# A change to a kernel

A Trainium2 kernel in raw Bass. Each change is traced through the code before it is run; then its result is given, and at the end why.

## The inputs

From the reference program:

~~~python
D_MODEL = 2048
BATCH = 1
SEQ = 256
DEPTH = 1
MEM_LEN = 256
MEM_HEADS = 4
MEM_HEAD_DIM = D_MODEL // MEM_HEADS
BLOCK_Q = 128
SB_HEADS = 8
SB_HEAD_DIM = D_MODEL // 16
SB_WIDTH = SB_HEADS * SB_HEAD_DIM
DIFF_HEADS = 8
DIFF_V_DIM = D_MODEL // 16
DIFF_QK_DIM = DIFF_V_DIM // 2
DIFF_Q_WIDTH = DIFF_HEADS * 2 * DIFF_QK_DIM
DIFF_WIDTH = DIFF_HEADS * DIFF_V_DIM
MIX_WIDTH = SB_WIDTH + DIFF_WIDTH
IN_SPLITS = (SB_WIDTH, SB_WIDTH, SB_WIDTH, DIFF_Q_WIDTH, DIFF_Q_WIDTH, DIFF_WIDTH)
IN_WIDTH = sum(IN_SPLITS)
ROPE_DIM = DIFF_QK_DIM // 4
ROPE_THETA = 500000.0
PEER_HEADS = 8
N_KEYS = 128
N_EXPERTS = N_KEYS * N_KEYS
PEER_TOPK = 16
PEER_QUERY_DIM = 256
PEER_HALF = PEER_QUERY_DIM // 2
PEER_TOKEN_BLOCK = 128
LN_EPS = 1e-5
RMS_EPS = 1e-6
DEEPNORM_ALPHA = (2 * DEPTH) ** 0.25
DEEPNORM_BETA = (8 * DEPTH) ** -0.25
kernel_name = "hybrid_stickbreak_diffattn_peer_deepnorm"
_drawn_inputs = setup_inputs
def setup_inputs(seed: int = 0) -> dict:
    key = jax.random.key(seed)
    ks = jax.random.split(key, 24)
    f32 = jnp.float32
    beta = DEEPNORM_BETA
    nrm = lambda k, shape: jax.random.normal(k, shape, dtype=f32)
    col_scale = jnp.concatenate([jnp.ones((2 * SB_WIDTH,), f32), beta * jnp.ones((SB_WIDTH,), f32),
                                 jnp.ones((2 * DIFF_Q_WIDTH,), f32), beta * jnp.ones((DIFF_WIDTH,), f32)])
    mkv_scale = jnp.concatenate([jnp.ones((D_MODEL,), f32), beta * jnp.ones((D_MODEL,), f32)])
    return {
        "x": nrm(ks[0], (BATCH, SEQ, D_MODEL)),
        "mem": nrm(ks[1], (BATCH, MEM_LEN, D_MODEL)),
        "w_in": nrm(ks[2], (DEPTH, D_MODEL, IN_WIDTH)) * (D_MODEL ** -0.5) * col_scale,
        "sb_norm_gain": 1.0 + 0.02 * nrm(ks[3], (DEPTH, SB_HEADS, SB_HEAD_DIM)),
        "df_lambda": 0.1 * nrm(ks[4], (DEPTH, 4, DIFF_QK_DIM)),
        "df_subln_gain": 1.0 + 0.02 * nrm(ks[5], (DEPTH, DIFF_V_DIM)),
        "w_o": nrm(ks[6], (DEPTH, MIX_WIDTH, D_MODEL)) * (MIX_WIDTH ** -0.5) * beta,
        "ln1_gain": 1.0 + 0.02 * nrm(ks[7], (DEPTH, D_MODEL)),
        "ln1_bias": 0.02 * nrm(ks[8], (DEPTH, D_MODEL)),
        "w_mq": nrm(ks[9], (DEPTH, D_MODEL, D_MODEL)) * (D_MODEL ** -0.5),
        "w_mkv": nrm(ks[10], (DEPTH, D_MODEL, 2 * D_MODEL)) * (D_MODEL ** -0.5) * mkv_scale,
        "w_mo": nrm(ks[11], (DEPTH, D_MODEL, D_MODEL)) * (D_MODEL ** -0.5) * beta,
        "ln2_gain": 1.0 + 0.02 * nrm(ks[12], (DEPTH, D_MODEL)),
        "ln2_bias": 0.02 * nrm(ks[13], (DEPTH, D_MODEL)),
        "w_pq": nrm(ks[14], (DEPTH, D_MODEL, PEER_HEADS * PEER_QUERY_DIM)) * (D_MODEL ** -0.5),
        "peer_sub_keys": nrm(ks[15], (DEPTH, 2, N_KEYS, PEER_HALF)) * (PEER_HALF ** -0.5),
        "peer_u": nrm(ks[16], (DEPTH, N_EXPERTS, D_MODEL)) * (D_MODEL ** -0.5),
        "peer_v": nrm(ks[17], (DEPTH, N_EXPERTS, D_MODEL)) * beta,
        "ln3_gain": 1.0 + 0.02 * nrm(ks[18], (DEPTH, D_MODEL)),
        "ln3_bias": 0.02 * nrm(ks[19], (DEPTH, D_MODEL)),
    }
def setup_inputs(seed=0):
    import zlib
    import numpy as np
    out = dict(_drawn_inputs(seed))
    spreads = {}
    factors = {'df_lambda': 3.234,
     'ln3_gain': 23.036,
     'ln3_bias': 23.541,
     'df_subln_gain': 2.676,
     'sb_norm_gain': 2.927}
    for name, (base, spread) in spreads.items():
        noise = np.random.default_rng([zlib.crc32(name.encode()), seed]).standard_normal(out[name].shape)
        drawn = base * np.exp(spread * noise) if base else spread * noise
        out[name] = __import__('jax').numpy.asarray(drawn.astype(out[name].dtype))
    for name, factor in factors.items():
        out[name] = (out[name] * factor).astype(out[name].dtype)
    return out
~~~

## The kernel

This version passes the check below. Parts that the changes do not touch are left out, as marked.

~~~python
import math
from collections import namedtuple
from contextlib import ExitStack
import concourse.bass as bass
from concourse import mybir
F32 = mybir.dt.float32
F32R = mybir.dt.float32r
U32 = mybir.dt.uint32
ALU = mybir.AluOpType
ACT = mybir.ActivationFunctionType
AX_X = mybir.AxisListType.X
P = 128
# ... lines 13 to 21 left out
        self.eng, self.sem, self.base, self.n = eng, sem, 0, 0
    def did(self, ins):
        ins.then_inc(self.sem, 1)
        self.n += 1
# ... lines 26 to 33 left out
def layer_program(nc, x, mem, w_in, sb_gain, df_lambda, df_gain, w_o, ln1_g, ln1_b, w_mq, w_mkv,
                  w_mo, ln2_g, ln2_b, w_pq, sub_keys, peer_u, peer_v, ln3_g, ln3_b, rope, out):
    D = x.shape[2]
    NT = x.shape[1] // P
    T = NT * P
    KB = D // P
    SK = 2
    NS = KB // SK
    NP = D // BANK
# ... lines 43 to 51 left out
    SB_SCALE, DF_SCALE, M_SCALE = DH ** -0.5, QD ** -0.5, (D // MH) ** -0.5
# ... lines 53 to 57 left out
    x2_dram = nc.dram_tensor("x2_scratch", (P, NT * D), F32, kind="Internal").ap()
    picked_dram = nc.dram_tensor("x2_picked_scratch", (16, D), F32, kind="Internal").ap()
    gates_by_one = gates_dram.rearrange("(e one) -> e one", one=1)
    gates_by_expert = gates_dram.rearrange("(e t) -> e t", t=T)
    with ExitStack() as ctx:
        def sb(name, cols, dt=F32):
            return ctx.enter_context(nc.sbuf_tensor(name, [P, cols], dt))
        def sem(name):
            return ctx.enter_context(nc.semaphore(name))
        RC = NT * D
# ... lines 68 to 76 left out
        HOME = {n: RING + s * RC for s, n in enumerate((2, 4, 6, 0, 1, 3, 5))}
# ... lines 78 to 87 left out
        before, neg_after, neg_ones = [masks[:, n * P:(n + 1) * P] for n in range(3)]
# ... lines 89 to 96 left out
        def mixed_rest(k):
            kind, b, hh = k // SBH, k % SBH // 2, k % 2
            c = kind * D + hh * SBW + b * T
# ... lines 100 to 105 left out
        sb_v, df_v = rows(r2)[:, :, 0:SBW], rows(r2)[:, :, SBW:D]
# ... lines 107 to 109 left out
        gain_b, bias_b = r4[:, 0:D], r4[:, D:2 * D]
# ... lines 111 to 136 left out
        HALF, QTR = D // 2, D // 4
        r5_parts = at("parts5", HOME[5], RC, F32R)
        v_raw = [r5[:, s * HALF:(s + 1) * HALF] for s in range(2)] + [r0[:, D + s * HALF:D + (s + 1) * HALF] for s in range(2)]
        v_hi, v_lo = [[parts_at] + [r5_parts[:, 2 * HALF + n * QTR:2 * HALF + (n + 1) * QTR]] +
                      [p3[:, (4 + 2 * s + n) * QTR:(5 + 2 * s + n) * QTR] for s in range(2)]
                      for n, parts_at in enumerate((mask_parts[:, 0:QTR], sbg_parts[:, SBW - QTR:SBW]))]
# ... lines 143 to 145 left out
        x2_back, y_out = rows(at("x2_back", 0, RC)), rows(at("y_out", RC, RC))
        ends = at("last_gain_bias", 2 * RC, 2 * D)
        gain3_b, bias3_b = ends[:, 0:D], ends[:, D:2 * D]
        lines = [r3[:, 0:D], ta[:, 0:D], ta[:, D:2 * D]]
        x2_lines, line_sum = r1[:, 0:D], r1[:, D:2 * D]
        HELD_V = 4
        FREE_V = NKEY - HELD_V
        held_v = at("held_v", 3 * RC, HELD_V * 2 * D, F32R)
# ... lines 154 to 163 left out
        def mixed_parts(q):
            return [(slice((2 * q + n) * T, (2 * q + n + 1) * T), 2 * (q % 2) + n) for n in range(2)]
# ... lines 166 to 216 left out
        row_sums, row_sum, neg_mean, square_sum = small[:, 65:69], small[:, 69:70], small[:, 70:71], small[:, 71:72]
        mvar = small[:, 113:117].rearrange("p (t c) -> p t c", t=NT)
        veps, rstd = small[:, 117:119], small[:, 119:121]
# ... lines 220 to 239 left out
        ss_ready, ms_ready, rms_ready, o_normed = sem("ss_ready"), sem("ms_ready"), sem("rms_ready"), sem("o_normed")
        do_ready, oT_ready, oT_hi, oT_copied = sem("do_ready"), sem("oT_ready"), sem("oT_hi"), sem("oT_copied")
        z_landed, gb_landed = sem("z_landed"), sem("gb_landed")
        var_ready, rstd_ready, x_ready = sem("var_ready"), sem("rstd_ready"), sem("x_ready")
        cs_ready, cmax_ready, cp_ready, cn_ready = sem("cs_ready"), sem("cmax_ready"), sem("cp_ready"), sem("cn_ready")
        cT_ready, cT_copied = sem("cT_ready"), sem("cT_copied")
        co_ready, co_hi, co_copied = sem("co_ready"), sem("co_hi"), sem("co_copied")
        keys_landed, keysT_ready, keysT_copied = sem("keys_landed"), sem("keysT_ready"), sem("keysT_copied")
        ks_ready, ks_copied = sem("ks_ready"), sem("ks_copied")
        spilled, x2_spilled, x2_landed = sem("spilled"), sem("x2_spilled"), sem("x2_landed")
        zeros_set, zeroed, g_added = sem("zeros_set"), sem("zeroed"), sem("g_added")
        sc_ready, top_ready, ntop_ready, gexp_ready = sem("sc_ready"), sem("top_ready"), sem("ntop_ready"), sem("gexp_ready")
        gsum_ready, gate_ready, idx_ready = sem("gsum_ready"), sem("gate_ready"), sem("idx_ready")
        u_landed = [sem(f"u_landed{s}") for s in range(US)]
        u_turned, u_hi_ready, u_lo_ready, u_used = sem("u_turned"), sem("u_hi_ready"), sem("u_lo_ready"), sem("u_used")
        gelu_ready = sem("gelu_ready")
        g_landed, e_scaled = [sem(f"g_landed{s}") for s in range(2)], sem("e_scaled")
        v_landed = [sem(f"v_landed{s}") for s in range(4)]
        e_hi_ready, e_lo_ready, v_hi_ready, v_lo_ready = sem("e_hi_ready"), sem("e_lo_ready"), sem("v_hi_ready"), sem("v_lo_ready")
        v_used, row_done = sem("v_used"), sem("row_done")
        pick_ready, pick_landed, x2_lines_landed = sem("pick_ready"), sem("pick_landed"), sem("x2_lines_landed")
        line_folded, pad_set = sem("line_folded"), sem("pad_set")
        line_landed = [sem(f"line_landed{s}") for s in range(3)]
        line_used, line_acted, line_weighed = sem("line_used"), sem("line_acted"), sem("line_weighed")
# ... lines 264 to 269 stand in the diff
        MKV0 = IN_PAIRS
        WO0 = MKV0 + w_mkv.shape[2] // (2 * BANK)
        MQ0 = WO0 + NP // 2
        MO0 = MQ0 + NP // 2
        PQ0 = MO0 + NP // 2
        BODIES = SBH // 2
        CREDIT = 2
        HELD = 3
        QUERY_LOADS = PQ0 * (PS // RAW)
        block = ctx.enter_context(nc.Block())
        @block.sync
        def _(sp):
            def load_x(qs):
                for q in qs:
                    cols = slice(q * BANK, (q + 1) * BANK)
                    sp.dma_start(x_in[:, :, cols], x_rows[:, :, cols]).then_inc(x_landed[q], 16)
            def load_pair(w, i, pair, first=False):
                for j in range(PS):
                    if not (first and j < RAW):
                        sp.wait_ge(lo_ready, pair * PS + (j + 1 - RAW))
                    cols = w[0][:, bass.ds(i * 2 * BANK + (j // NS) * BANK, BANK)]
                    src = cols.rearrange("(s k p) n -> s p k n", s=NS, p=P)[j % NS]
                    dst = raw[j % RAW].rearrange("p (k n) -> p k n", k=SK)
                    sp.dma_start(dst, src).then_inc(w_landed[j % RAW], 16)
# ... lines 294 to 297 left out
            sp.dma_start(mem_in, mem_rows).then_inc(mem_landed, 16)
            with sp.Fori(1, IN_PAIRS) as i:
                load_pair(w_in, i, i)
            for w, first_pair in ((w_mkv, MKV0), (w_o, WO0), (w_mq, MQ0), (w_mo, MO0)):
                with sp.Fori(0, w.shape[2] // (2 * BANK)) as i:
                    load_pair(w, i, i + first_pair)
            def load_query_weights(pair, js):
                rows_of = w_pq[0].rearrange("(m q k s) n -> m q s k n", m=2, q=4, k=KB // 2)
                for j in js:
                    sp.wait_ge(lo_ready, (PQ0 + pair) * PS + (j + 1 - RAW))
                    m, k = j % NS // 4, SK * (j % 4)
                    cols = slice((2 * pair + j // NS) * BANK, (2 * pair + j // NS + 1) * BANK)
                    for q in range(4):
                        dst = raw[j % RAW][32 * q:32 * q + 32, :].rearrange("p (k n) -> p k n", k=SK)
                        sp.dma_start(dst, rows_of[m][q][:, k:k + SK, cols]).then_inc(w_landed[j % RAW], 16)
            load_query_weights(0, range(12))
            sp.wait_ge(x_ready, 16)
            for c in range(8):
                dst = picked_dram.rearrange("t (c k s) -> t c k s", c=8, s=32)[:, c]
                sp.dma_start(dst, by_mixed(x2[P - PICKED:P, 1, :])[:, c // 4, :, c % 4]).then_inc(spilled, 16)
            load_query_weights(0, range(12, PS))
            load_query_weights(1, range(PS))
            def load_u(i, h, slot):
                src = peer_u[0][bass.ds(i * P, P), h * (D // 2):(h + 1) * (D // 2)]
                src = src.rearrange("(c r) (q x) -> q r c x", c=4, q=4)
                for q in range(4):
                    dst = u_raw[slot][32 * q:32 * q + 32, :].rearrange("p (c x) -> p c x", c=4)
                    sp.dma_start(dst, src[q]).then_inc(u_landed[slot], 16)
            sp.wait_ge(spilled, 16 * 8)
            sp.wait_ge(x2_spilled, 16 * 16)
            sp.wait_ge(turned, 32)
            for u in range(US):
                load_u(u // 2, u % 2, u)
            for u in range(US, 8):
                sp.wait_ge(u_turned, u - US + 1)
                load_u(u // 2, u % 2, u % US)
            with sp.Fori(0, (UNITS - 8) // 6 - 0) as n:
                for k in range(6):
                    u = 8 + k
                    sp.wait_ge(u_turned, n * 6 + (u - US + 1))
                    load_u(n * 3 + u // 2, u % 2, u % US)
            for u in range(8 + (UNITS - 8) // 6 * 6, UNITS):
                sp.wait_ge(u_turned, u - US + 1)
                load_u(u // 2, u % 2, u % US)
            def load_gates(i, b):
                sp.dma_start(g_ring[b][:, 0:ET], gates_by_expert[bass.ds(i * P, P), 0:ET]).then_inc(g_landed[b], 16)
            def load_v(i, b, first=False, halves=(0, 1)):
                for n in halves:
                    if first and b == 0:
                        sp.wait_ge(u_turned, UNITS - n)
                    elif not first:
                        sp.wait_ge(v_lo_ready, i * 4 + (2 * n + 2 - 8))
                    sp.dma_start(v_raw[2 * b + n], peer_v[0][bass.ds(i * NKEY, NKEY), n * HALF:(n + 1) * HALF])\
                        .then_inc(v_landed[2 * b + n], 16)
            sp.wait_ge(g_added, NT * PH * TOPK * 16)
            for b in range(2):
                load_gates(b, b)
            for b in (1, 0):
                load_v(b, b, first=True)
            def load_rest(i, b, more=True):
                load_v(i, b, halves=(0,))
                if more:
                    sp.wait_ge(e_scaled, i)
                    load_gates(i + 1, 1 - b)
                load_v(i, b, halves=(1,))
            sp.wait_ge(e_scaled, 1)
            load_gates(2, 0)
            with sp.Fori(1, NKEY // 2 - 1) as i:
                for b in range(2):
                    load_rest(i * 2 + b, b)
            for b in range(2):
                load_rest(NKEY - 2 + b, b, more=b == 0)
# ... lines 370 to 376 stand in the diff
        def _(pe):
            def turn(src, group, nth):
                if nth >= 4:
                    pe.wait_ge(turned_taken, nth - 3)
                for k in (2 * group, 2 * group + 1):
                    for t in range(NT):
                        c = (k % 2) * T + t * P
                        m = nc.tensor.transpose(ps[:, 4 + nth % 4, c:c + P], src[:, t, k * P:(k + 1) * P], ident[:, :])
                m.then_inc(turned, 1)
            def part_products(kind, w, parts_of, nth, b0, opens=False, closes=False):
                for k in range(SK):
                    kk = nth * SK + k
                    first, last = kk == 0 and opens, kk == KB - 1 and closes
                    for nb in range(NT if kind == "rows" else 4):
                        for n, a in enumerate(parts_of):
                            if kind == "rows":
                                m = nc.tensor.matmul(ps[:, b0 + nb, :], a[kk][:, nb * P:(nb + 1) * P],
                                                     w[:, k * BANK:(k + 1) * BANK], start=first and n == 0, stop=last)
                            else:
                                m = nc.tensor.matmul(ps[:, b0 + nb // 2, (nb % 2) * T:(nb % 2 + 1) * T],
                                                     w[:, k * BANK + nb * P:k * BANK + (nb + 1) * P], a[kk],
                                                     start=first and nb % 2 == 0 and n == 0, stop=last and nb % 2 == 1,
                                                     skip_group_check=True)
# ... lines 400 to 410 left out
            def last_panel(pair, acts, flip):
# ... lines 412 to 416 left out
                for t in range(NT):
                    for j in ends:
                        hi, lo = w_hi[j % SPLIT], w_lo[j % SPLIT]
                        for k in range(SK):
                            kk = j % NS * SK + k
                            a_hi, a_lo = acts[0][kk], acts[1][kk]
                            for n, (a, w) in enumerate(((a_hi, hi), (a_hi, lo), (a_lo, hi))):
# ... lines 424 to 466 left out
            def attention_body(b, kind):
# ... lines 468 to 509 left out
                for hh in range(2):
# ... lines 511 to 516 left out
                    m = nc.tensor.matmul(ps[:, 7, hh * T + P:(hh + 1) * T], w[:, T:ZC], r2[:, bass.ds(v0 + D, DH)],
                                         start=False, stop=True)
                m.then_inc(o_ready, 1)
                for hh in range(2):
                    pe.wait_ge(pw_ready, b * 2 + hh + 1)
                    for c, src in enumerate((s_t0[:, 2 * hh, :], s_t1[hh][:, 0, 0:P], s_t1[hh][:, 0, P:T])):
# ... lines 523 to 525 left out
                for hh in range(2):
# ... lines 527 to 532 left out
                    m = nc.tensor.matmul(ps[:, 6, hh * T + P:(hh + 1) * T], pT[hh][:, T:ZC],
                                         r2[:, bass.ds(v0 + D, DH)], start=False, stop=True)
# ... lines 535 to 680 left out
            def products(t, q, tiles_e, tiles_v):
                c = slice(t * P, (t + 1) * P)
                hi, lo = tiles_v[0][q], tiles_v[1][q]
                for n, (e, v) in enumerate(((tiles_e[0], hi), (tiles_e[0], lo), (tiles_e[1], hi))):
# ... lines 685 to 726 left out
        def _(act):
# ... lines 728 to 733 left out
            def copy_turned(dst, nth, groups):
                for g in groups:
                    act.wait_ge(turned, nth + g + 1)
                    nc.scalar.activation(dst[:, g * 2 * T:(g + 1) * 2 * T], ps[:, 4 + (nth + g) % 4, :],
                                         ACT.Copy).then_inc(turned_hi, 1)
            def copy_turned_norm(nth, pair):
                for g in range(8):
                    act.wait_ge(turned, nth + g + 1)
                    nc.scalar.activation(p1[:, g * 2 * T:(g + 1) * 2 * T], ps[:, 4 + g % 4, :], ACT.Copy)\
# ... lines 743 to 745 left out
            def split_hi(pair, js, start=False):
                for j in js:
# ... lines 748 to 754 left out
                    nc.scalar.activation(w_hi[j % SPLIT], raw[j % RAW], ACT.Copy).then_inc(hi_ready, 1)
            def take(kind, dst, col, pair, s, b0):
                act.wait_ge(w_used, pair * PS + (s + 1) * NS)
                if kind == "rows":
                    nc.scalar.activation(dst[:, :, bass.ds(col, BANK)], ps[:, b0:b0 + 2, :],
                                         ACT.Copy).then_inc(proj_taken, 1)
                else:
                    nc.scalar.activation(dst[:, bass.ds(col, 2 * BANK)], bank(b0, 2), ACT.Copy).then_inc(proj_taken, 1)
# ... lines 763 to 807 left out
            def attention_body(b, kind):
                for hh in range(2):
                    act.wait_ge(dfT_ready, b * 2 + hh + 1)
                    nc.scalar.activation(dfT[hh], ps[:, 4 + hh, :], ACT.Copy).then_inc(dfT_copied, 1)
                pair = b + MKV0
                for hh in range(2):
                    act.wait_ge(z_ready, b * 2 + hh + 1)
                    for dst, src, func, scale in ((e_z[hh], ps[:, 2 + hh, 0:ZC], ACT.Copy, SB_SCALE),
                                                  (sp_z[hh], e_z[hh], ACT.Abs, 1.0), (sp_z[hh], sp_z[hh], ACT.Exp, -1.0)):
                        steps.did(nc.scalar.activation(dst, src, func, scale=scale))
# ... lines 818 to 821 left out
                for hh in range(2):
                    for st in range(2):
                        n = 2 * hh + st
                        nc.scalar.activation(s_t0[:, n, :], s_t0[:, n, :], ACT.Exp, bias=nmx[:, n:n + 1],
                                             scale=DF_SCALE, accum_out=dsum[:, n:n + 1])
                        m = nc.scalar.activation(s_t1[hh][:, st, :], s_t1[hh][:, st, :], ACT.Exp,
                                                 bias=nmx[:, 4 + n:5 + n], scale=DF_SCALE,
# ... lines 829 to 843 left out
                for hh in range(2):
                    act.wait_ge(pT_ready, b * 2 + hh + 1)
                    nc.scalar.activation(pT[hh], ps[:, 4 + hh, 0:ZC], ACT.Copy).then_inc(pT_copied, 1)
# ... lines 847 to 853 left out
                nc.scalar.activation(p1[:, bass.ds(b * 2 * T, 2 * T)], ps[:, 2, :], ACT.Copy).then_inc(oT_hi, 1)
                split_hi(pair, range(16, 19))
                act.wait_ge(oT_ready, b * 2 + 2)
                nc.scalar.activation(p1[:, bass.ds(b * 2 * T + SBH * T, 2 * T)], ps[:, 7, :],
                                     ACT.Copy).then_inc(oT_hi, 1)
# ... lines 859 to 872 left out
            def share_exps(h):
                act.wait_ge(cmax_ready, h + 1)
                for t in range(NT):
                    n = 2 * h + t
                    m = nc.scalar.activation(c_p[:, h, t, :], ps[:, 4 + h, t * T:(t + 1) * T], ACT.Exp,
                                             bias=nmx[:, n:n + 1], scale=M_SCALE, accum_out=dsum[:, n:n + 1])
                m.then_inc(cp_ready, 1)
            def copy_shares(h):
                act.wait_ge(cT_ready, h + 1)
                nc.scalar.activation(c_pT[:, h, :, :], ps[:, h, :].rearrange("p (m q) -> p m q", m=NT),
                                     ACT.Copy).then_inc(cT_copied, 1)
# ... lines 884 to 889 left out
            for g in range(KB // 2):
                act.wait_ge(co_ready, g + 1)
                nc.scalar.activation(p1[:, g * 2 * T:(g + 1) * 2 * T], ps[:, 4 + g % 4, :], ACT.Copy)\
# ... lines 893 to 896 left out
            nc.scalar.activation(keysT[:, :], ps[:, 7, 0:2 * NKEY], ACT.Copy).then_inc(keysT_copied, 1)
            copy_turned_norm(24, PQ0)
            def copy_scores(n, tk, panels=NP):
                act.wait_ge(ks_copied, panels + CREDIT)
                nc.scalar.activation(tk.sc, r6[:, bass.ds(n * 2 * NKEY, 2 * NKEY)], ACT.Copy).then_inc(sc_ready, 1)
            def gate_exps(n, tk):
                act.wait_ge(top_ready, n + 1)
                nc.scalar.activation(tk.ntop, tk.top[:, 0:1], ACT.Copy, scale=-1.0).then_inc(ntop_ready, 1)
                act.wait_ge(ntop_ready, n + 1)
                nc.scalar.activation(tk.top, tk.top, ACT.Exp, bias=tk.ntop, accum_out=tk.gsum).then_inc(gexp_ready, 1)
            def gate_shares(n, tk):
                act.wait_ge(gexp_ready, n + 1)
                act.wait_ge(gsum_ready, n + 1)
                nc.scalar.activation(gate_all[:, bass.ds(n * TOPK, TOPK)], tk.top, ACT.Copy, scale=tk.gsum).then_inc(gate_ready, 1)
            def unit_hi(u, slot):
                act.wait_ge(u_turned, u + 1)
                nc.scalar.activation(u_hi[slot][:, :], u_t[slot][:, :], ACT.Copy).then_inc(u_hi_ready, 1)
            for i in range(NP // 2):
                def take_scores(s):
                    act.wait_ge(ks_ready, i * 2 + s + 1)
                    nc.scalar.activation(key_scores[:, :, bass.ds((i * 2 + s) * BANK, BANK)],
                                         ps[:, 4 + 2 * s:6 + 2 * s, :], ACT.Copy).then_inc(ks_copied, 1)
                def take_queries(s):
# ... lines 920 to 922 left out
                    nc.scalar.activation(pq_st[s].rearrange("p b t -> p (b t)"), bank(2 * s, 2),
                                         ACT.Copy).then_inc(proj_taken, 1)
# ... lines 925 to 977 left out
            def expert_parts(i, b, first=False):
# ... lines 979 to 981 left out
                nc.scalar.activation(e_hi[b][:, 0:ET], E[:, bass.ds(i * ET, ET)], ACT.Copy).then_inc(e_hi_ready, 1)
            def v_part(i, pair, b, q, first=False):
# ... lines 984 to 987 left out
                nc.scalar.activation(v_hi[q], v_raw[2 * b + q // 2][:, q % 2 * QTR:(q % 2 + 1) * QTR],
                                     ACT.Copy).then_inc(v_hi_ready, 1)
# ... lines 990 to 1013 left out
            def held_expert_parts(i):
                act.wait_ge(e_scaled, i + 1)
                if i == FREE_V:
                    act.wait_ge(pad_set, 2)
                nc.scalar.activation(e_tiles(i, 0)[0][:, 0:ET], E[:, i * ET:(i + 1) * ET], ACT.Copy).then_inc(e_hi_ready, 1)
            def held_v_part(i, q):
                b = i % 2
                if q % 2 == 0:
                    act.wait_ge(v_landed[2 * b + q // 2], i // 2 * 16 + 16)
                nc.scalar.activation(held_hi[i - FREE_V][q], v_raw[2 * b + q // 2][:, q % 2 * QTR:(q % 2 + 1) * QTR],
                                     ACT.Copy).then_inc(v_hi_ready, 1)
            v_parts(FREE_V // 2 - 1, 0)
            for q in range(4):
                v_part(FREE_V - 1, FREE_V // 2 - 1, 1, q)
                if q == 1:
                    held_expert_parts(FREE_V)
            act.wait_ge(e_lo_ready, FREE_V - 4)
            for i in range(FREE_V, NKEY):
                for q in range(4):
                    held_v_part(i, q)
                    if q == 1 and i < NKEY - 1:
                        held_expert_parts(i + 1)
            for q in range(4):
                act.wait_ge(z_done, q + 1)
                nc.scalar.activation(ps[:, q, :], y_out[:, 0, q * BANK:(q + 1) * BANK], ACT.Copy,
                                     accum_out=row_sums[:, q:q + 1]).then_inc(sum_done, 1)
            act.wait_ge(sum_done, 4)
# ... lines 1041 to 1046 stand in the diff
            pool.sem_inc(o_normed, CREDIT)
            for dst, v in ((ident, 0.0), (before, 1.0), (neg_after, -1.0), (neg_ones, -1.0), (causal, 0.0)):
                steps.did(pool.memset(dst[:, :], v))
            steps.did(pool.memset(nhalf, -0.5))
            steps.wait()
            steps.did(pool.affine_select(out=ident[:, :], in_=ident[:, :], compare_op=ALU.not_equal, fill=1.0,
                                         base=0, pattern=[[-1, P]], channel_multiplier=1))
            steps.did(pool.affine_select(out=before[:, :], in_=before[:, :], compare_op=ALU.is_gt, fill=0.0,
                                         base=0, pattern=[[1, P]], channel_multiplier=-1))
            steps.did(pool.affine_select(out=neg_after[:, :], in_=neg_after[:, :], compare_op=ALU.is_gt, fill=0.0,
                                         base=0, pattern=[[-1, P]], channel_multiplier=1))
            steps.did(pool.affine_select(out=causal[:, P:T], in_=causal[:, P:T], compare_op=ALU.is_ge,
                                         fill=NEG_BIG, base=0, pattern=[[-1, P]], channel_multiplier=1))
            steps.did(pool.iota(iota[:, :], pattern=[[1, TOPK]], base=0, channel_multiplier=0,
                                allow_small_or_imprecise_dtypes=True))
            steps.did(pool.iota(token[:, :], pattern=[[P, NT], [0, PH]], base=0, channel_multiplier=1,
                                allow_small_or_imprecise_dtypes=True))
            steps.wait()
            pool.sem_inc(consts_ready, 1)
            ZW = 2048
            zeros = ta[:, 2048:2048 + ZW]
            pool.memset(zeros, 0.0).then_inc(zeros_set, 1)
            pool.wait_ge(zeros_set, 1)
# ... lines 1070 to 1099 left out
            for n, (g, b) in enumerate(((ln1_g, ln1_b), (ln2_g, ln2_b))):
# ... lines 1101 to 1110 left out
                nc.gpsimd.tensor_tensor(rstd, veps, nhalf[:, 0:NT], ALU.pow).then_inc(rstd_ready, 1)
# ... lines 1112 to 1118 left out
            for t in range(NT):
                for c in range(8):
                    dst = x2_dram[:, t * D + c * T:t * D + (c + 1) * T].rearrange("p (k s) -> p k s", s=32)
                    pool.dma_start(dst, by_mixed(x2[:, t, :])[:, c // 4, :, c % 4]).then_inc(x2_spilled, 16)
            for n in range(NT * PH):
# ... lines 1124 to 1128 left out
                for j in range(n * TOPK, (n + 1) * TOPK):
                    pool.indirect_dma_start(gates_by_one, bass.IndirectOffsetOnAxis(ap=idx_all[:, j:j + 1], axis=0),
                                            gate_all[:, j:j + 1], None, compute_op=ALU.add).then_inc(g_added, 16)
            pool.wait_ge(pick_ready, 1)
            for j in range(GROUPED):
                to, of = slice(PICKED * j, PICKED * j + PICKED), slice(P - PICKED, P)
# ... lines 1135 to 1149 left out
                carry_wait()
                k = c % PICKED
                pool.indirect_dma_start(lines[c % 3], None, (peer_u if c < PICKED else peer_v)[0],
                                        bass.IndirectOffsetOnAxis(ap=line_of[:, k:k + 1], axis=0)).then_inc(line_landed[c % 3], 16)
            pool.wait_ge(line_used, LINES + 1)
            for n, rows_left in enumerate((64, 32, 16)):
                if n:
                    pool.wait_ge(line_folded, 16 * n)
                pool.dma_start(line_sum[0:rows_left, :], line_sum[rows_left:2 * rows_left, :], accum_op=ALU.add)\
                    .then_inc(line_folded, 16)
            for held in held_e_hi + held_e_lo:
                m = pool.memset(held[:, ET:T].bitcast(F32), 0.0)
            m.then_inc(pad_set, 1)
            pool.wait_ge(e_lo_ready, NKEY - 32)
            pool.dma_start(gain3_b, ln3_g[0].partition_broadcast(P)).then_inc(gb_landed, 16)
            pool.dma_start(bias3_b, ln3_b[0].partition_broadcast(P)).then_inc(gb_landed, 16)
            for n in range(4):
                pool.wait_ge(e_lo_ready, NKEY - 28 + 4 * n)
                half = slice(n * HALF, (n + 1) * HALF)
                pool.dma_start(x2_back.rearrange("p t n -> p (t n)")[:, half], x2_dram[:, half]).then_inc(x2_landed, 16)
            pool.wait_ge(x2_landed, 64)
            pool.wait_ge(line_folded, 48)
            pool.dma_start(x2_back[P - PICKED:P, 1, :], line_sum[0:PICKED, :], accum_op=ALU.add).then_inc(line_folded, 16)
# ... lines 1173 to 1178 stand in the diff
            def chain(ins):
                steps.did(ins)
                steps.wait()
            def turned_lo(dst, nth, groups):
                for g in groups:
                    hi, lo = [r[:, g * 2 * T:(g + 1) * 2 * T] for r in dst]
                    dve.wait_ge(turned_hi, nth + g + 1)
                    nc.vector.tensor_tensor(lo, ps[:, 4 + (nth + g) % 4, :], hi.bitcast(F32),
                                            ALU.subtract).then_inc(turned_taken, 1)
            def split_lo(pair, js):
                for j in js:
                    dve.wait_ge(hi_ready, pair * PS + j + 1)
                    nc.vector.tensor_tensor(w_lo[j % SPLIT], raw[j % RAW], w_hi[j % SPLIT].bitcast(F32),
                                            ALU.subtract).then_inc(lo_ready, 1)
            nc.vector.memset(r1[:, 0:P + 256], 0.0).then_inc(idle_tile_set, 1)
            turned_lo((p0, p4), 0, range(2))
            split_lo(0, range(2))
            turned_lo((p0, p4), 0, range(2, 4))
            split_lo(0, range(2, 5))
            turned_lo((p0, p4), 0, range(4, 6))
            split_lo(0, range(5, 7))
            turned_lo((p0, p4), 0, range(6, 8))
            split_lo(0, [7])
            split_lo(0, range(8, 15))
            dve.wait_ge(small_landed, 64)
            for n in range(2):
                steps.did(nc.vector.tensor_tensor(lam_pr, lam_in[:, 2 * n * QD:(2 * n + 1) * QD],
                                                  lam_in[:, (2 * n + 1) * QD:(2 * n + 2) * QD], ALU.mult))
                steps.wait()
                steps.did(nc.vector.tensor_reduce(lam_s[:, n:n + 1], lam_pr, AX_X, ALU.add))
                steps.wait()
            dve.sem_inc(roped, 1)
            steps.did(nc.vector.tensor_scalar(dfg[:, :], dfg[:, :], 1.0 - LAMBDA_INIT, None, ALU.mult))
# ... lines 1212 to 1214 left out
            steps.did(nc.vector.tensor_scalar(neg_lam, neg_lam, -LAMBDA_INIT, None, ALU.add))
# ... lines 1216 to 1222 left out
            for t in range(NT):
# ... lines 1224 to 1226 left out
                steps.did(nc.vector.tensor_tensor(both, part, cos_t, ALU.mult))
                steps.did(nc.vector.tensor_tensor(cross[:, :, 0:HR], part[:, :, HR:ROT], sin_t[:, :, 0:HR], ALU.mult))
                steps.did(nc.vector.tensor_tensor(cross[:, :, HR:ROT], part[:, :, 0:HR], sin_t[:, :, HR:ROT], ALU.mult))
                steps.wait()
                steps.did(nc.vector.tensor_tensor(part, both, cross, ALU.add))
# ... lines 1232 to 1241 left out
            def rms_norm(b, nth, src_bank, sums, root, gain_of, dst):
                dve.wait_ge(ss_ready, nth)
                nc.vector.tensor_scalar(sums, sums, 1.0 / DH, RMS_EPS, ALU.mult, ALU.add).then_inc(ms_ready, 1)
                dve.wait_ge(rms_ready, nth)
                for c in range(4):
                    m = nc.vector.scalar_tensor_tensor(out=dst[:, c, :], in0=ps[:, src_bank, c * P:(c + 1) * P],
                                                       scalar=root[:, c:c + 1], in1=gain_of(c // 2),
                                                       op0=ALU.mult, op1=ALU.mult)
                m.then_inc(o_normed, 1)
            def attention_body(b):
                pair = b + MKV0
                for hh in range(2):
                    dve.wait_ge(e_ready, b * 2 + hh + 1)
                    chain(nc.vector.scalar_tensor_tensor(out=sp_z[hh], in0=e_z[hh], scalar=0.0, in1=sp_z[hh],
                                                         op0=ALU.max, op1=ALU.add))
                    chain(nc.vector.tensor_tensor(e_z[hh], e_z[hh], sp_z[hh], ALU.subtract))
                    nc.vector.tensor_tensor(diag_of(sp_z[hh]), diag_of(sp_z[hh]), before2, ALU.mult)\
# ... lines 1259 to 1261 left out
                for st in range(2):
                    steps.did(nc.vector.tensor_tensor(s_t0[:, st:4:2, :], ps[:, 6 + st, 0:T].rearrange("p (h c) -> p h c", h=2),
                                                      causal[:, P:T].unsqueeze(1).to_broadcast([P, 2, P]), ALU.add))
                for hh in range(2):
                    steps.did(nc.vector.tensor_tensor(s_t1[hh], ps[:, 4:6, hh * T:(hh + 1) * T],
                                                      causal[:, :].unsqueeze(1).to_broadcast([P, 2, T]), ALU.add))
# ... lines 1268 to 1272 left out
                nc.vector.tensor_scalar(nmx, mx, -DF_SCALE, None, ALU.mult).then_inc(smax_ready, 1)
                for hh in range(2):
                    dve.wait_ge(stick_ready, b * 2 + hh + 1)
                    nc.vector.tensor_tensor(e_z[hh], e_z[hh], ps[:, 2 + hh, 0:ZC], ALU.add).then_inc(wexp_in, 1)
                for hh in range(2):
                    dve.wait_ge(wexp_out, b * 2 + hh + 1)
                    nc.vector.tensor_tensor(diag_of(sp_z[hh]), diag_of(sp_z[hh]), before2, ALU.mult)\
# ... lines 1280 to 1282 left out
                chain(nc.vector.tensor_scalar(c2, rsum, neg_lam, None, ALU.mult))
                for hh in range(2):
                    p2 = (s_t0[:, 2 * hh + 1, :], s_t1[hh][:, 1, :])
                    p1 = (s_t0[:, 2 * hh, :], s_t1[hh][:, 0, :])
                    for n in range(2):
                        c = 4 * n + 2 * hh
                        steps.did(nc.vector.tensor_scalar(p2[n], p2[n], c2[:, c + 1:c + 2], None, ALU.mult))
                    steps.wait()
                    for n in range(2):
                        c = 4 * n + 2 * hh
                        m = nc.vector.scalar_tensor_tensor(out=p1[n], in0=p1[n], scalar=rsum[:, c:c + 1], in1=p2[n],
                                                           op0=ALU.mult, op1=ALU.add)
# ... lines 1295 to 1313 left out
            def residual(z, x_old, first_pair):
                for q in range(NP):
                    pair, s = first_pair + q // 2, q % 2
                    cols = slice(q * BANK, (q + 1) * BANK)
                    split_lo(pair, range(4 + 8 * s, 11 + 8 * s - int(q == NP - 1)))
                    if q == NP - 1:
                        dve.wait_ge(first_half_done, 1 + int(first_pair == MO0))
                        steps.did(nc.vector.scalar_tensor_tensor(out=z[:, 0, cols], in0=x_old[:, 0, cols], scalar=ALPHA,
                                                                 in1=ps[:, 2 - 2 * s, :], op0=ALU.mult, op1=ALU.add))
# ... lines 1323 to 1325 left out
                        nc.vector.scalar_tensor_tensor(out=z[:, 1, cols], in0=x_old[:, 1, cols], scalar=ALPHA,
                                                       in1=ps[:, 3 - 2 * s, :], op0=ALU.mult, op1=ALU.add).then_inc(proj_taken, 1)
# ... lines 1328 to 1331 left out
                    for t in range(NT):
                        m = nc.vector.scalar_tensor_tensor(out=z[:, t, cols], in0=x_old[:, t, cols], scalar=ALPHA,
                                                           in1=ps[:, 2 - 2 * s + t, :], op0=ALU.mult, op1=ALU.add)
# ... lines 1335 to 1345 left out
            def norm(z, dst, nth, turned_before, pair):
# ... lines 1347 to 1350 left out
                nc.vector.tensor_scalar(veps, mvar[:, :, 1], LN_EPS, None, ALU.add).then_inc(var_ready, 1)
# ... lines 1352 to 1361 left out
                def normalize(g):
                    for t in range(NT):
                        for o, i, gain in zip(out_pieces(dst[:, t], g), pieces(z[:, t], g), pieces(gain_b, g)):
                            m = nc.vector.scalar_tensor_tensor(out=o, in0=i, scalar=mvar[:, t, 0:1], in1=gain,
                                                               op0=ALU.subtract, op1=ALU.mult)
                        steps.did(m)
                    if g == 0:
                        dve.wait_ge(rstd_ready, nth + 1)
                    for t in range(NT):
                        steps.wait(but=NT - 1 - t)
                        now, bias = [a[:, g * T:(g + 1) * T] for a in (dst[:, t], bias_b)]
                        m = nc.vector.scalar_tensor_tensor(out=now, in0=now, scalar=rstd[:, t:t + 1], in1=bias,
                                                           op0=ALU.mult, op1=ALU.add)
# ... lines 1375 to 1389 left out
            def cross_max(h):
# ... lines 1391 to 1393 left out
                nc.vector.tensor_scalar(nmx[:, 2 * h:2 * h + 2], mx[:, 2 * h:2 * h + 2], -M_SCALE, None,
                                        ALU.mult).then_inc(cmax_ready, 1)
            def cross_shares(h):
                dve.wait_ge(cp_ready, h + 1)
                chain(nc.vector.reciprocal(rsum[:, 2 * h:2 * h + 2], dsum[:, 2 * h:2 * h + 2]))
                for t in range(NT):
                    m = nc.vector.tensor_scalar(c_p[:, h, t, :], c_p[:, h, t, :], rsum[:, 2 * h + t:2 * h + t + 1], None,
                                                ALU.mult)
# ... lines 1402 to 1423 left out
            def search(n, tk, gap):
                both = [slice(s * NKEY, (s + 1) * NKEY) for s in range(2)]
                first = [slice(16 * s, 16 * s + 8) for s in range(2)]
                second = [slice(16 * s + 8, 16 * s + 16) for s in range(2)]
# ... lines 1428 to 1441 left out
                steps.did(nc.vector.tensor_tensor(grid(tk.cand), tk.val[:, 0:16].unsqueeze(2).to_broadcast([P, TOPK, TOPK]),
                                                  tk.val[:, 16:32].unsqueeze(1).to_broadcast([P, TOPK, TOPK]), ALU.add))
# ... lines 1444 to 1465 left out
                steps.did(nc.vector.tensor_tensor(tk.hot_v.rearrange("p (n i j) -> p n i j", n=2, i=TOPK),
                                                  tk.hot.rearrange("p (n i j) -> p n i j", n=2, i=TOPK),
                                                  tk.ixf.rearrange("p (n j) -> p n j", n=2).unsqueeze(2)
                                                  .to_broadcast([P, 2, TOPK, TOPK]), ALU.mult))
                gap(12)
                steps.did(nc.vector.tensor_reduce(tk.picked, grid(tk.hot_v), AX_X, ALU.add))
                gap(13)
                steps.did(nc.vector.scalar_tensor_tensor(out=tk.idxf, in0=tk.picked[:, 0:16], scalar=float(NKEY),
                                                         in1=tk.picked[:, 16:32], op0=ALU.mult, op1=ALU.add))
# ... lines 1475 to 1477 left out
                nc.vector.tensor_scalar(idx_all[:, bass.ds(n * TOPK, TOPK)], tk.idxf, float(T), token[:, bass.ds(n, 1)],
                                        ALU.mult, ALU.add).then_inc(idx_ready, 1)
# ... lines 1480 to 1522 left out
            def scale(i, b):
                dve.wait_ge(g_landed[b], i // 2 * 16 + 16 if isinstance(i, int) else i * 8 + (16 - 8 * b))
                now = E[:, bass.ds(i * ET, ET)]
                nc.vector.tensor_tensor(now, now, g_ring[b][:, 0:ET], ALU.mult).then_inc(e_scaled, 1)
            def rests(i, b, between=lambda q: None, last=False):
# ... lines 1528 to 1532 left out
                for q in range(4):
# ... lines 1534 to 1536 left out
                    if q == 0 and not last:
                        scale(i + 1, 1 - b)
                    between(q)
            dve.wait_ge(gelu_ready, 1 + HELD)
            scale(0, 0)
            dve.wait_ge(gelu_ready, NKEY - 1 + HELD)
            def dot_quarter(n):
# ... lines 1544 to 1548 left out
                part = slice(q * BANK, (q + 1) * BANK)
                m = nc.vector.tensor_tensor_reduce(lines[c % 3][:, part], lines[c % 3][:, part], x2_lines[:, part],
                                                   1.0, 0.0, ALU.mult, ALU.add, line_quarter[:, n:n + 1])
                if q == 3:
                    m.then_inc(line_used, 1)
            def add_quarter(n):
# ... lines 1555 to 1562 left out
                part = slice(q * BANK, (q + 1) * BANK)
                if c == 0:
                    m = nc.vector.tensor_scalar(line_sum[:, part], lines[slot][:, part], line_dot[:, 0:1], None, ALU.mult)
                else:
                    m = nc.vector.scalar_tensor_tensor(out=line_sum[:, part], in0=lines[slot][:, part],
                                                       scalar=line_dot[:, c:c + 1], in1=line_sum[:, part],
                                                       op0=ALU.mult, op1=ALU.add)
                if q == 3:
                    m.then_inc(line_used, 1)
            for i in range(NKEY):
                def line_work(q):
                    for first, work in ((LINE_FROM, dot_quarter), (SUM_FROM, add_quarter)):
                        for k, n in enumerate(line_items(first, i) if i >= first else ()):
# ... lines 1576 to 1578 left out
                if i == ACTED - 2:
                    dve.wait_ge(line_used, LINES // 2)
                    nc.vector.tensor_reduce(line_dot, line_quarter.rearrange("p (c q) -> p c q", q=4), AX_X,
                                            ALU.add).then_inc(line_used, 1)
                if i == ACTED + 2:
                    dve.wait_ge(line_acted, 1)
                    dve.wait_ge(pick_landed, 2 * GROUPED * 16)
                    nc.vector.scalar_tensor_tensor(out=line_dot, in0=line_act, scalar=1.0 / ALPHA, in1=line_gate,
                                                   op0=ALU.mult, op1=ALU.mult).then_inc(line_weighed, 1)
            chunk = [slice(q * BANK, (q + 1) * BANK) for q in range(NP)]
            halves_of = [slice(n * D // 2, (n + 1) * D // 2) for n in range(2)]
            def last_residual(t, q):
                return nc.vector.scalar_tensor_tensor(out=y_out[:, t, chunk[q]], in0=x2_back[:, t, chunk[q]], scalar=ALPHA,
                                                      in1=ps[:, 4 * t + q, :], op0=ALU.mult, op1=ALU.add)
            def second_half(q):
                dve.wait_ge(row_done, 2 + q)
                steps.did(last_residual(1, q))
                steps.wait()
                steps.did(nc.vector.bn_stats(stats[:, 1, q, :], y_out[:, 1, chunk[q]]))
            def scaled(t, src, ends):
                for c in ends:
                    nc.vector.scalar_tensor_tensor(out=y_out[:, t, c], in0=src[:, c], scalar=rstd[:, t:t + 1],
                                                   in1=bias3_b[:, c], op0=ALU.mult, op1=ALU.add).then_inc(y_ready, 1)
            dve.wait_ge(row_done, 1)
            dve.wait_ge(x2_landed, 64)
            for q in range(NP):
                last_residual(0, q).then_inc(z_done, 1)
            dve.wait_ge(line_folded, 64)
            second_half(0)
            dve.wait_ge(sum_done, NP)
            chain(nc.vector.tensor_reduce(row_sum, row_sums, AX_X, ALU.add))
            nc.vector.tensor_scalar(neg_mean, row_sum, -1.0 / D, None, ALU.mult).then_inc(mean_done, 1)
# ... lines 1611 to 1624 stand in the diff
            nc.vector.tensor_scalar(veps[:, 1:2], mvar[:, 1, 1:2], LN_EPS, None, ALU.add).then_inc(var_ready, 1)
            for c in halves_of:
                steps.did(nc.vector.scalar_tensor_tensor(out=y_out[:, 1, c], in0=y_out[:, 1, c], scalar=mvar[:, 1, 0:1],
                                                         in1=gain3_b[:, c], op0=ALU.subtract, op1=ALU.mult))
            dve.wait_ge(rstd_ready, 4)
            steps.wait()
            scaled(1, y_out[:, 1], [halves_of[0], chunk[2], chunk[3]])
_INS = ["x", "mem", "w_in", "sb_norm_gain", "df_lambda", "df_subln_gain", "w_o", "ln1_gain", "ln1_bias",
        "w_mq", "w_mkv", "w_mo", "ln2_gain", "ln2_bias", "w_pq", "peer_sub_keys", "peer_u", "peer_v",
        "ln3_gain", "ln3_bias"]
def rope_table(tokens, rot):
    import numpy as np
    half = rot // 2
    freq = np.power(np.float32(ROPE_THETA), -np.arange(half, dtype=np.float32) * np.float32(2.0) / np.float32(rot))
    ang = np.arange(tokens, dtype=np.float32)[:, None] * freq.astype(np.float32)[None, :]
    cos, sin = np.cos(ang), np.sin(ang)
    return np.concatenate([cos, cos, -sin, sin], axis=1).astype(np.float32)
def kernel(**inputs):
    import numpy as np
    import concourse.bacc as bacc
    from concourse.bass_utils import run_bass_kernel_spmd as run
    nc = bacc.Bacc("TRN2", target_bir_lowering=False, num_devices=1)
    arrays = {f"in_{n}_dram": np.ascontiguousarray(inputs[n]) for n in _INS}
# ... lines 1648 to 1654 left out
~~~

## The check

Each version is built for the chip and then run in the instruction-level simulator with its race detector on. The run must end, and the outputs must be finite and agree with the reference within bounds. A version can fail by a data race, a semaphore race, a deadlock, NaN or inf, wrong values, a read of memory that it has not written, or a refusal by the build. The simulator fills memory that was never written with NaN and refuses most reads of bytes that still belong to an earlier tile.

## Change 1, to the kernel above

~~~diff
--- before.py
+++ after.py
@@ -264,6 +264,9 @@
         waited, waited_dve = sem("waited"), sem("waited_dve")
         z_done, sum_done, mean_done, square_done = sem("z_done"), sem("sum_done"), sem("mean_done"), sem("square_done")
         y_ready, y_stored = sem("y_ready"), sem("y_stored")
+        gained = sem("gained")
+        first_y_scaled, first_y_ready = sem("first_y_scaled"), sem("first_y_ready")
+        y_halves = [slice(n * D // 2, (n + 1) * D // 2) for n in range(2)]
         idle_tile_set = sem("idle_tile_set")
         PS = 2 * NS
         IN_PAIRS = w_in.shape[2] // (2 * BANK)
@@ -370,7 +373,10 @@
             stores = ((0, 0, 2), (0, 2, 4), (1, 0, 2), (1, 2, 3), (1, 3, 4))
             for n, (t, first, end) in enumerate(stores):
                 cols = slice(first * BANK, end * BANK)
-                sp.wait_ge(y_ready, n + 1)
+                if t == 0:
+                    sp.wait_ge(first_y_ready, n + 1)
+                else:
+                    sp.wait_ge(y_ready, n - 1)
                 sp.dma_start(out_rows[:, t, cols], y_out[:, t, cols]).then_inc(y_stored, 16)
             sp.wait_ge(y_stored, 16 * len(stores))
         @block.tensor
@@ -1041,6 +1047,10 @@
             act.wait_ge(mean_done, 1)
             nc.scalar.activation(bank(0, 4), y_out[:, 0, :], ACT.Square, bias=neg_mean, accum_out=square_sum)\
                 .then_inc(square_done, 1)
+            act.wait_ge(rstd_ready, 3)
+            act.wait_ge(gained, 2)
+            for c in y_halves:
+                nc.scalar.activation(y_out[:, 0, c], x2_back[:, 0, c], ACT.Copy, scale=rstd[:, 0:1]).then_inc(first_y_scaled, 1)
         @block.gpsimd
         def _(pool):
             steps = Steps(pool, pool_step)
@@ -1173,6 +1183,10 @@
             for t in range(NT):
                 pool.wait_ge(var_ready, 3 + t)
                 nc.gpsimd.tensor_tensor(rstd[:, t:t + 1], veps[:, t:t + 1], nhalf[:, 0:1], ALU.pow).then_inc(rstd_ready, 1)
+                if t == 0:
+                    for n, c in enumerate(y_halves):
+                        pool.wait_ge(first_y_scaled, n + 1)
+                        nc.gpsimd.tensor_tensor(y_out[:, 0, c], y_out[:, 0, c], bias3_b[:, c], ALU.add).then_inc(first_y_ready, 1)
         @block.vector
         def _(dve):
             steps = Steps(dve, dve_step)
@@ -1611,14 +1625,12 @@
             dve.wait_ge(gb_landed, 208)
             dve.wait_ge(mean_done, 1)
             for c in halves_of:
-                steps.did(nc.vector.scalar_tensor_tensor(out=x2_back[:, 0, c], in0=y_out[:, 0, c], scalar=neg_mean,
-                                                         in1=gain3_b[:, c], op0=ALU.add, op1=ALU.mult))
+                nc.vector.scalar_tensor_tensor(out=x2_back[:, 0, c], in0=y_out[:, 0, c], scalar=neg_mean,
+                                               in1=gain3_b[:, c], op0=ALU.add, op1=ALU.mult).then_inc(gained, 1)
             second_half(1)
             dve.wait_ge(square_done, 1)
             nc.vector.tensor_scalar(veps[:, 0:1], square_sum, 1.0 / D, LN_EPS, ALU.mult, ALU.add).then_inc(var_ready, 1)
             second_half(2)
-            dve.wait_ge(rstd_ready, 3)
-            scaled(0, x2_back[:, 0], halves_of)
             second_half(3)
             steps.wait()
             chain(nc.vector.bn_aggr(mvar[:, 1, :], stats[:, 1].rearrange("p q c -> p (q c)")))
~~~

### Trace

1. The diff, hunk by hunk.
- Semaphores: adds `gained`, `first_y_scaled`, `first_y_ready`, and `y_halves` (two column slices of D // 2 = 1024).
- SP: row-0 stores wait on `first_y_ready` at n + 1; row-1 stores wait on `y_ready` at n - 1.
- ACT: after the Square, waits `rstd_ready` 3 and `gained` 2, then two Copies from `x2_back[:, 0, c]` to `y_out[:, 0, c]` with scale `rstd[:, 0:1]`.
- Pool: between the two `pow` instructions, two in-place adds of `bias3_b[:, c]` into `y_out[:, 0, c]`.
- DVE: the two gain instructions count on `gained` instead of `steps`; `dve.wait_ge(rstd_ready, 3)` and `scaled(0, ...)` are gone.

2. SP counts. `stores` is ((0,0,2),(0,2,4),(1,0,2),(1,2,3),(1,3,4)). For n = 0 and 1 the waits are `first_y_ready` 1 and 2. For n = 2, 3, 4 they are `y_ready` 1, 2, 3. With `scaled(0, ...)` removed, `y_ready` gets increments only from `scaled(1, y_out[:, 1], [halves_of[0], chunk[2], chunk[3]])`, which makes three. Their columns are 0:1024, 1024:1536 and 1536:2048, which equal the three row-1 stores with BANK = 512. The pool halves 0:1024 and 1024:2048 equal the two row-0 stores. Each semaphore has one incrementing engine, so no wait has two sources. `y_stored` still reaches 80.

3. Can ACT overwrite `y_out[:, 0, c]` while something still reads it? Its readers are the four sum Copies, the Square, and the two DVE gain instructions. DVE gets past `sum_done` NP = 4 only when the sum Copies are complete. The Square increments `square_done`; DVE waits on that before `veps[:, 0:1]` and `var_ready`; Pool waits `var_ready` 3 before the `pow` that brings `rstd_ready` to 3. ACT's `act.wait_ge(rstd_ready, 3)` therefore follows completion of its own Square. The DVE readers are covered by `act.wait_ge(gained, 2)`, which both instructions must reach. `second_half` touches only `y_out[:, 1, ...]`.

4. Does ACT read finished data? `x2_back[:, 0, c]` is written by the DVE gain instructions, each with `.then_inc(gained, 1)`, and ACT needs both. The increment is on the producing instruction, so it signals completion. `rstd[:, 0:1]` is written by Pool with `rstd_ready` attached. Values 1 and 2 come from the two earlier norms, one each as printed by `.then_inc(rstd_ready, 1)` in the two-entry loop; the t = 0 `pow` makes 3. The increment to 4 lies after Pool's waits on `first_y_scaled`, so it cannot stand in for 3.

5. `var_ready`: the norms give 1 and 2, `veps[:, 0:1]` gives 3 and `veps[:, 1:2]` gives 4. Previously DVE paused at `rstd_ready` 3 between them. Could the fourth now stand in for the third? Both come from DVE, and between them lie `second_half(2)`, `second_half(3)`, `steps.wait()` and the `bn_aggr` chain. The Trainium skill's PSUM page says the VectorE queue is strict FIFO, and Pool's `wait_ge(var_ready, 3)` is a threshold that stays true at 4. The two writes go to different columns, and Pool's t = 0 reads only column 0.

6. Pool adds. Trip n = 0 waits `first_y_scaled` 1, reads `y_out[:, 0, 0:1024]` and `bias3_b[:, 0:1024]`, and writes in place. Trip n = 1 waits 2 and takes 1024:2048. ACT may be writing the second half while Pool adds the first; the bytes are disjoint. Is `bias3_b` landed? Pool only issued that DMA, and issue is not completion. DVE waits `gb_landed` 208 before the gain instructions; these raise `gained`; ACT waits on it; `first_y_scaled` follows. The landing is thus ordered before Pool's read through three engines.

7. Same-engine neighbours on Pool. The `pow` writes `rstd[:, 0:1]` and the adds do not read it. The t = 1 `pow` reads `veps[:, 1:2]` and writes `rstd[:, 1:2]`, disjoint from the adds. Between partitions, the GPSIMD warning concerns data another core wrote; here every element stays on its own partition. SP reads `y_out[:, 0]` only after `first_y_ready`.

8. Does the removed bookkeeping uncover anything on DVE? Taking two instructions out of `steps` means the `steps.wait()` in `second_half(1)` no longer counts them. What that wait protects there is `last_residual(1, 1)` ahead of `bn_stats`, still counted by `steps.did`. Later DVE code does not read `x2_back[:, 0]`: `last_residual(1, q)` reads `x2_back[:, 1]`. The gain writes over `x2_back[:, 0]` follow the row-0 residual reads, whose `z_done` increments ACT waits for before its sums, and DVE waits for the sums. The removed `rstd_ready` 3 wait belonged to `scaled(0, ...)`; the row-1 scaling has its own `dve.wait_ge(rstd_ready, 4)`.

9. Deadlock? Pool now holds back `rstd_ready` 4 until both adds are issued, so DVE's last scaling depends on ACT. ACT needs `gained` 2, issued before `second_half(1)`, and `rstd_ready` 3, which needs `var_ready` 3 and `square_done`. None needs `rstd_ready` 4. SP blocks only on outputs already described. There is no cycle.

10. Legality. ACT.Copy with a [P, 1] scale pointer already occurs in `gate_shares` as `scale=tk.gsum`; the ScalarE page describes a [128,1] per-partition pointer scale. Source and destination are SBUF tiles named by `at`, whose default dtype line is left out, but DVE already writes them as FP32 results. Pool's add has only SBUF operands, with no PSUM. No new SBUF storage is taken. Three more semaphores are added; roughly 83 are visible near the hunk and the rest are in left-out lines, so the total cannot be formed exactly, though no nearness to a limit shows.

11. Values. Row 0 was ((y - mean) * gain) * rstd + bias. It is now the same product from ACT, then the bias from Pool. `neg_mean` and `gain3_b` are unchanged, and Copy adds no bias. A separate rounding of the product is the only possible difference.

12. Weighing. No fault was found. The riskiest new access is ACT overwriting `y_out[:, 0, c]`, which `act.wait_ge(gained, 2)` and `act.wait_ge(rstd_ready, 3)` close against DVE and the Square. Next is Pool's read of `bias3_b`, closed by `dve.wait_ge(gb_landed, 208)` through `gained` and `first_y_scaled`. The forecast is that the version passes, with the unseen semaphore total as the main residue.

Verdict before the run: it passes the check (chance of passing: 92 in 100).

### Result

The version passed the check. It also gave the right result on a Trainium2 chip.

## Why change 1 passed

A near version was refused by the build:

~~~text
ValueError: I-11396: Engine Pool is invalid for TensorScalarPtr instruction. Must be DVE. A scalar_tensor_tensor runs only on the Vector engine (DVE), and the compiler refuses the program. Use nc.vector.scalar_tensor_tensor
  line 1661, in kernel: layer_program(nc, *args, out)
  line 1048, in layer_program: @block.gpsimd
  line 1184, in _: nc.gpsimd.scalar_tensor_tensor(out=y_out[:, 0, c], in0=x2_back[:, 0, c], scalar=rstd[:, 0:1],
~~~

From that version to this one (the hunks that bear on the fault; 2 others are left out):

~~~diff
--- before.py
+++ after.py
@@ -1046,4 +1048,8 @@
             nc.scalar.activation(bank(0, 4), y_out[:, 0, :], ACT.Square, bias=neg_mean, accum_out=square_sum)\
                 .then_inc(square_done, 1)
+            act.wait_ge(rstd_ready, 3)
+            act.wait_ge(gained, 2)
+            for c in y_halves:
+                nc.scalar.activation(y_out[:, 0, c], x2_back[:, 0, c], ACT.Copy, scale=rstd[:, 0:1]).then_inc(first_y_scaled, 1)
         @block.gpsimd
         def _(pool):
@@ -1179,9 +1185,7 @@
                 nc.gpsimd.tensor_tensor(rstd[:, t:t + 1], veps[:, t:t + 1], nhalf[:, 0:1], ALU.pow).then_inc(rstd_ready, 1)
                 if t == 0:
-                    pool.wait_ge(rstd_ready, 3)
-                    for n in range(2):
-                        c = slice(n * D // 2, (n + 1) * D // 2)
-                        nc.gpsimd.scalar_tensor_tensor(out=y_out[:, 0, c], in0=x2_back[:, 0, c], scalar=rstd[:, 0:1],
-                                                       in1=bias3_b[:, c], op0=ALU.mult, op1=ALU.add).then_inc(first_y_ready, 1)
+                    for n, c in enumerate(y_halves):
+                        pool.wait_ge(first_y_scaled, n + 1)
+                        nc.gpsimd.tensor_tensor(y_out[:, 0, c], y_out[:, 0, c], bias3_b[:, c], ALU.add).then_inc(first_y_ready, 1)
         @block.vector
         def _(dve):
~~~

The change splits the last multiply-add of the first 128-row output tile (`y_out[:, 0]`) between two engines. It could most easily have broken in the choice of instruction for Pool. This version has ACT multiply with `ACT.Copy, scale=rstd[:, 0:1]`, and Pool only adds with `nc.gpsimd.tensor_tensor(..., bias3_b[:, c], ALU.add)`.

The near version instead had Pool do both at once, with `nc.gpsimd.scalar_tensor_tensor(... scalar=rstd[:, 0:1] ...)`. The build refused it: "Engine Pool is invalid for TensorScalarPtr instruction. Must be DVE." That rule comes from the message. A Pool `tensor_tensor` is the kind of instruction the passing kernel already gives Pool for `pow`, and the GPSIMD page describes an elementwise add as running there.

The split adds a handoff through `y_out[:, 0, c]`, and the code orders it. `act.wait_ge(rstd_ready, 3)` follows the Square, whose `square_done` DVE awaits before `var_ready` reaches 3. `act.wait_ge(gained, 2)` needs both DVE gain instructions, so the operand is written and the old row is read. `pool.wait_ge(first_y_scaled, n + 1)` puts each add after its Copy, and `sp.wait_ge(first_y_ready, n + 1)` puts each store after its add.

`bias3_b` has landed by then, because DVE passes `dve.wait_ge(gb_landed, 208)` before raising `gained`.

The trace in hindsight. The forecast was right. Steps 3, 4 and 6 decided it: they order ACT's overwrite, its operands and Pool's read of the bias.

Step 10 is the thin one. For Pool it says only that the add "has only SBUF operands", and does not ask whether Pool may run the instruction, which is what the near version failed on. It also rests on left-out lines for the dtype. Its "roughly 83" recounts as 78 printed semaphores before the change (81 with its three) plus the `u_landed` list, whose length `US` is not printed; the build settles the total.

Step 5 leans on queue order between two DVE instructions; the passing run reports no race there. The chip's right result settles the separate rounding in step 11.

To carry over. When a change moves a fused multiply-add from the Vector engine to Pool, check that Pool may run that very instruction, not just that its operands lie in SBUF. If the work is split over two engines instead, follow each handoff semaphore from producer to consumer.
